# A change to a kernel

A Trainium2 kernel in Tile. Each change is traced through the code before it is run; then its result is given, and at the end why.

## The inputs

From the reference program:

~~~python
D_MODEL = 1024
BATCH = 1
SEQ = 256
DEPTH = 2
N_META = 16
D_MIX = D_MODEL
ATTN_WIDTH = D_MIX // 2
CONV_CH = D_MIX - ATTN_WIDTH
N_ATTN_HEADS = 4
V_HEAD_DIM = ATTN_WIDTH // N_ATTN_HEADS
HEAD_DIM = V_HEAD_DIM // 2
QK_WIDTH = N_ATTN_HEADS * 2 * HEAD_DIM
IN_WIDTH = 2 * QK_WIDTH + ATTN_WIDTH + 2 * CONV_CH
CONV_WIDTH = 31
D_FF = -(-8 * D_MODEL // (3 * 256)) * 256
ROPE_THETA = 10000.0
Q_BLOCK = 128
NORM_EPS = 1e-5
DEPTH_2 = 1
GDN_HEADS = 8
GDN_DK = 128
GDN_DV = 128
GDN_CONV = 4
GDN_CHUNK = 64
DIL_PATTERN = ((128, 1), (512, 4), (2048, 16))
DIL_HEADS_PER_GROUP = 4
DIL_HD = 128
DIL_BLOCK = 128
N_EXPERTS = 64
TOP_K = 8
N_GROUPS = 8
TOPK_GROUPS = 4
D_EXPERT = 256
D_SHARED = 256
ROUTE_SCALE = 2.5
MOE_TOKEN_BLOCK = 512
EPS = 1e-6
GDN_QK_W = GDN_HEADS * GDN_DK
GDN_V_W = GDN_HEADS * GDN_DV
N_DIL_GROUPS = len(DIL_PATTERN)
DIL_HEADS = N_DIL_GROUPS * DIL_HEADS_PER_GROUP
DIL_W = DIL_HEADS * DIL_HD
DIL_OUT_W = DIL_HEADS_PER_GROUP * DIL_HD
def setup_inputs(seed=0):
    out = dict(first_inputs(seed))
    for name, value in second_inputs(seed + 1).items():
        if name != "x":
            out[name + "_2"] = value
    return out
def setup_inputs(seed=0):
    import zlib
    import numpy as np
    out = dict(_drawn_inputs(seed))
    spreads = {}
    factors = {'gdn_norm_g_2': 3.454, 'dil_q_norm_g_2': 6.506, 'dil_k_norm_g_2': 4.086}
    for name, (base, spread) in spreads.items():
        noise = np.random.default_rng([zlib.crc32(name.encode()), seed]).standard_normal(out[name].shape)
        drawn = base * np.exp(spread * noise) if base else spread * noise
        out[name] = __import__('jax').numpy.asarray(drawn.astype(out[name].dtype))
    for name, factor in factors.items():
        out[name] = (out[name] * factor).astype(out[name].dtype)
    return out
~~~

## The kernel

This version passes the check below. Parts that the changes do not touch are left out, as marked.

~~~python
import math
from contextlib import ExitStack
import numpy as np
import concourse.bass as bass
import concourse.tile as tile
from concourse import mybir
from concourse._compat import with_exitstack
F32 = mybir.dt.float32
F32R = mybir.dt.float32r
I32 = mybir.dt.int32
AF = mybir.ActivationFunctionType
OP = mybir.AluOpType
NM, S, D = 16, 256, 1024
T = NM + S
QT = ((0, 16), (16, 128), (144, 128))
KC = D // 128
# ... lines 17 to 26 left out
AHEAD = 5
PR0 = 9
ORDER = ("svacpnwwww", "svacpnwwww")
GQ, GK, GV, GZ, GB, DQ, DK, DV, GA, GBB = 0, 1024, 2048, 3072, 4096, 4112, 5648, 7184, 8720, 9744
BIG = 1e6
LEAD = 6
MANY = {128: 4, 64: 22, 32: 32}
RANK = {128: LEAD, 64: LEAD + MANY[128], 32: 64 - MANY[32]}
CAP = np.array([64] * LEAD + [c for c, n in MANY.items() for _ in range(n)])
# ... lines 36 to 41 stand in the diff
    a = np.arange(128)
    c0, c1, c2, c3 = {}, {}, {}, {}
    c0["ident"] = np.eye(128)
    c0["ones"] = np.ones((128, 128))
    c0["triu"] = (a[:, None] <= a[None, :])
    p = np.zeros((128, 128))
    for m in range(128):
        if m % 64 < 32:
# ... lines 50 to 70 left out
    c3["slot"] = np.tile(np.arange(128)[None, :] + 1 - BIG, (128, 1))
# ... lines 72 to 74 left out
    for n, v in (("keyc", key), ("row", e), ("cap", CAP)):
# ... lines 76 to 85 left out
def dap(src, off, dims):
    return bass.AP(tensor=src.tensor, offset=src.offset + off, ap=dims)
def body(tc, I, out, dbg=None, stages=("b1", "mix", "moe")):
    ctx = ExitStack()
    with ctx:
        K(ctx, tc, I, out, dbg or {}).run(stages)
class K:
    def __init__(s, ctx, tc, I, out, dbg):
        s.ctx, s.tc, s.nc, s.I, s.out, s.dbg = ctx, tc, tc.nc, I, out, dbg
        nc = tc.nc
        s.nraw, s.nhi, s.late = 3, 3, False
        s.V, s.A, s.PE, s.G, s.SP = nc.vector, nc.scalar, nc.tensor, nc.gpsimd, nc.sync
        s.cp = ctx.enter_context(tc.tile_pool(name="cp", bufs=1))
        s.wp = ctx.enter_context(tc.tile_pool(name="wp", bufs=1))
        s.hp = ctx.enter_context(tc.tile_pool(name="hp", bufs=1))
        s.bp_ = [ctx.enter_context(ExitStack()) for _ in range(2)]
        s.bp = [e.enter_context(tc.tile_pool(name="bp" + n, bufs=1, side=n, reuse_waits="tile"))
                for e, n in zip(s.bp_, ("left", "right"))]
        s.xp = {}
        s.pp_ = ctx.enter_context(ExitStack())
        s.pp = s.pp_.enter_context(tc.tile_pool(name="pp", bufs=1, space=bass.MemoryType.PSUM))
# ... lines 107 to 113 left out
    def mm(s):
        return s.pm() if s.late else s.pp.tile([128, 512], F32, name="mm", bufs=3)
    def ax(s):
        return s.pm() if s.late else s.pp.tile([128, 512], F32, name="ax", bufs=3)
    def dx(s):
        return s.pp.tile([128, 512], F32, name="dx", bufs=2)
    def consts(s, pool, i):
        arr, off = BLOBS[i]
        t = pool.tile([128, arr.shape[1]], F32, name=f"blob{i}")
        s.SP.dma_start(t, s.I[f"blob{i}"])
        return {k: t[:, o:o + n] for k, (o, n) in off.items()}
    def weights(s, src, r0, nk, c0, split=True, ld=None):
        with s.tc.high_priority(offset=PRI):
            ld = ld or src.ap[-2][0]
            raw = s.wp.tile([128, 8, 256], F32, name="raw", bufs=s.nraw)
            s.SP.dma_start(raw[:, :nk], dap(src, r0 * ld + c0, [[ld, 128], [128 * ld, nk], [1, 256]]))
            if not split:
                return raw
            hi = s.wp.tile([128, 8, 256], F32R, name="hi", bufs=s.nhi)
            lo = s.wp.tile([128, 8, 256], F32R, name="lo", bufs=s.nhi)
            h2 = (nk + 1) // 2
            for a, b in ((0, h2), (h2, nk)):
                s.A.copy(hi[:, a:b], raw[:, a:b])
                s.V.tensor_tensor(lo[:, a:b], raw[:, a:b], hi[:, a:b].bitcast(F32), op=OP.subtract)
            return hi, lo
    def mm3(s, ps, w, k, c, x, kx, t0, n, start, stop):
        a, b = w[0][:, k, c:c + 128], w[1][:, k, c:c + 128]
        xh, xl = x[0][:, kx, t0:t0 + n], x[1][:, kx, t0:t0 + n]
        s.PE.matmul(ps[:, :n], a, xh, start=start, stop=False)
        s.PE.matmul(ps[:, :n], a, xl, start=False, stop=False)
        s.PE.matmul(ps[:, :n], b, xh, start=False, stop=stop)
    def block2(s, wb, x, t0, n, bank=None):
        bank = bank or s.mm
        ps = [bank(), bank()]
        tot, i = sum(nk for _, nk, _ in wb), 0
        for w, nk, k0 in wb:
            for k in range(nk):
                for p, c in zip(ps, (0, 128)):
                    s.mm3(p, w, k, c, x, k0 + k, t0, n, i == 0, i == tot - 1)
                i += 1
        return ps
    def tok2(s, w, x):
        ps = [s.mm(), s.mm()]
        for k in range(KC):
            for i, p in enumerate(ps):
# ... lines 159 to 163 left out
        return ps
    def rsqrt(s, out, in_, eps, scale):
        s.A.activation(out, in_, AF.Sqrt, bias=eps[:out.shape[0]], scale=scale)
        s.V.reciprocal(out, out)
    def columns(s, pool, to, names, eng, **kw):
        n = sum(r for _, r in names)
        pv = pool.tile([128, 128], F32, name="pv_" + names[0][0], **kw)
        po, o = {}, 0
        for nme, r in names:
            eng.dma_start(pv[o:o + r, :], dap(s.I[nme], 0, [[128, r], [1, 128]]))
# ... lines 174 to 176 left out
        s.PE.transpose(t[:, :n], pv[:n], s.C["ident"][:n, :n])
# ... lines 178 to 180 left out
    def run(s, stages):
        s.moe_next = "moe" in stages
        tc, cp, V = s.tc, s.cp, s.V
        with tc.high_priority(offset=FIRST):
            s.C = s.consts(cp, 0)
        s.eps5 = cp.tile([128, 1], F32, name="eps5")
        V.memset(s.eps5, 1e-5)
        s.eps6 = cp.tile([128, 1], F32, name="eps6")
        V.memset(s.eps6, 1e-6)
        if "b1" in stages:
            with tc.tile_pool(name="ap1", bufs=1, side="right") as s.ap:
                s.first_block()
        elif "mix" in stages:
            s.h = s.hp.tile([128, KC, T], F32, name="h", bufs=2)
            s.SP.dma_start(s.h, s.I["h_in"])
        if "h" in s.dbg:
            s.SP.dma_start(s.dbg["h"], s.h[:, :, NM:])
        if "mix" in stages:
            with tc.tile_pool(name="ap2", bufs=1, side="right", reuse_waits="tile") as s.ap:
                s.mixer()
        elif "moe" in stages:
            s.mod = cp.tile([128, 6, KC], F32, name="mod")
            s.SP.dma_start(s.mod, s.I["mod_in"])
            s.gf = cp.tile([128, KC], F32, name="gf")
            s.SP.dma_start(s.gf, s.I["gf_in"])
            s.xm = s.hp.tile([128, KC, T], F32, name="xm", tag="h", bufs=2)[:, :, :S]
            s.SP.dma_start(s.xm, s.I["xm_in"])
            with tc.tile_pool(name="ap2", bufs=1, side="right", reuse_waits="tile") as s.ap:
# ... lines 209 to 212 left out
        if "moe" in stages:
# ... lines 214 to 217 left out
            s.pp = s.ctx.enter_context(tc.tile_pool(name="pq", bufs=1, space=bass.MemoryType.PSUM, reuse_waits="tile"))
            s.ap = s.ctx.enter_context(tc.tile_pool(name="ap3", bufs=1, side="right", reuse_waits="tile"))
            s.moe()
    def norm_in(s, h, g, t0, n):
        ap, A, V = s.ap, s.A, s.V
# ... lines 223 to 235 left out
        with s.tc.high_priority(offset=200):
            s.rsqrt(r[:, sl], ss[:, :n], s.eps5, 1.0 / D)
        return (xh, xl), r
    def first_params(s):
        I, V, A, PE, ap, ident = s.I, s.V, s.A, s.PE, s.ap, s.C["ident"]
        cwr = ap.tile([124, 2, 128], F32, name="cwr", tag="sq", bufs=3)
        for l in range(2):
            s.G.dma_start(cwr[:, l, :], dap(I["conv_w"], l * CW * 512, [[128, 124], [1, 128]]))
        cw = ap.tile([128, 2, 124], F32, name="cw")
        t = s.ax()
        for l in range(2):
            PE.transpose(t[:, l * 124:(l + 1) * 124], cwr[:, l, :], ident[:124, :124])
        V.tensor_scalar(cw.rearrange("p a b -> p (a b)"), t[:, :248], 0.5, None, op0=OP.mult)
        lamv = ap.tile([128, 4, 2, 64], F32, name="lamv", tag="vf", bufs=2)
        for i, nme in enumerate(("lam_q1", "lam_k1", "lam_q2", "lam_k2")):
            s.G.dma_start(lamv[:, i], dap(I[nme], 0, [[0, 128], [64, 2], [1, 64]]))
# ... lines 252 to 263 left out
    def first_block(s):
        nc, I, V, A, PE, SP, ap, cp = s.nc, s.I, s.V, s.A, s.PE, s.SP, s.ap, s.cp
        C, ident = dict(s.C), s.C["ident"]
        xin = s.big(0, F32, (2, D))
        xm = s.big(1, F32, (D,))[:NM]
        with s.tc.high_priority(offset=FIRST):
            for o in range(0, D, D // 2):
                SP.dma_start(xin[:, :, o:o + D // 2], dap(I["x"], o, [[D, 128], [128 * D, 2], [1, D // 2]]))
            SP.dma_start(xm, I["meta_tokens"])
            P = s.columns(ap, ap, (("norm1_g", 16), ("b_glu", 16)), SP, tag="scr", bufs=3)
        h = s.hp.tile([128, KC, T], F32, name="h", bufs=2)
        for k in range(KC):
            p = s.ax()
            ks = slice(k * 128, (k + 1) * 128)
            PE.transpose(p[:, 0:NM], xm[:, ks], ident[:NM, :NM])
            for i in range(2):
                PE.transpose(p[:, NM + i * 128:NM + (i + 1) * 128], xin[:, i, ks], ident)
            V.tensor_copy(h[:, k], p[:, :T])
        s.scr, s.row = dict(tag="scr", bufs=3), dict(tag="qraw", bufs=2)
        s.nsq = dict(tag="sq", bufs=3)
        for l in range(2):
# ... lines 285 to 299 left out
            acc = sub(s1, nz, 4)
# ... lines 301 to 320 left out
            for i, (t0, n) in enumerate(((tq, nq), (0, T))):
# ... lines 322 to 324 left out
                for b in range(2):
                    w = s.weights(w_in, 0, 8, 512 * i + 256 * b)
                    for j, p in enumerate(s.block2([(w, 8, 0)], x, t0, n)):
                        raw = ap.tile([128, T], F32, name="qraw", bufs=2)
# ... lines 329 to 379 left out
                at = [s.ap.tile([128, KC * T], F32, name="at", tag=t) for t in ("xl", "xh")]
# ... lines 381 to 498 left out
            ps = [(s.mm, s.mm, s.mm, s.dx, s.dx, s.ax)[j]() for j in range(AHEAD)]
# ... lines 500 to 530 left out
            for b in range(4):
                ws = [(s.weights(I["w_down"][l], k0 * 128, nk, 256 * b), nk, k0) for k0, nk in ((0, 8), (8, 8), (16, 6))]
# ... lines 533 to 539 left out
    def ada(s):
        I, V, A, ap = s.I, s.V, s.A, s.ap
# ... lines 542 to 547 left out
        s.mod = s.cp.tile([128, 6, KC], F32, name="mod")
        s.nada = 0
    def ada_parts(s, n, ws=()):
        V, A, PE, ap = s.V, s.A, s.PE, s.ap
        mod = s.mod.rearrange("p a b -> p (a b)")
        for i in range(s.nada, s.nada + n):
# ... lines 554 to 559 left out
            row = ap.tile([128, 256], F32, name="adarow", **s.row)
# ... lines 561 to 565 left out
    def ada_ahead(s, n):
        ws = []
        for i in range(s.nada, s.nada + n):
            w = s.ap.tile([128, KC, 256], F32, name="wada", tag=("xh", "xl")[len(ws) % 2])
            src = s.I["w_ada_2"][0]
# ... lines 571 to 574 left out
    def mix_begin(s):
        P, V, cp = s.P2, s.V, s.cp
# ... lines 577 to 581 left out
        A, PE, hs = s.A, s.PE, slice(NM, T)
# ... lines 583 to 587 left out
    def mixer(s):
        nc, I, V, A, PE, SP, ap, cp = s.nc, s.I, s.V, s.A, s.PE, s.SP, s.ap, s.cp
        s.C2 = s.consts(ap, 2)
        C, C2, ident = s.C, s.C2, s.C["ident"]
# ... lines 592 to 599 left out
        P, mod, h = s.P2, s.mod, s.h
# ... lines 601 to 609 left out
        with s.tc.high_priority(offset=PRI):
# ... lines 611 to 617 left out
        xh = ap.tile([128, KC, S], F32R, name="hh")
        xl = ap.tile([128, KC, S], F32R, name="hl")
        x = (xh, xl)
        for k in range(KC):
# ... lines 622 to 624 left out
            last = V.scalar_tensor_tensor(xl[:, k], t, mod[:, 0, k:k + 1], xh[:, k].bitcast(F32), op0=OP.add, op1=OP.subtract)
# ... lines 626 to 652 left out
        V.tensor_tensor(yb[1], ybf, yb[0].bitcast(F32), op=OP.subtract)
# ... lines 654 to 666 left out
        for b in range(4):
            sg = []
# ... lines 669 to 702 left out
    def gdn_scalars(s, x, w_in):
        I, V, A, PE, ap = s.I, s.V, s.A, s.PE, s.ap
        raw = ap.tile([128, KC, 16], F32, name="wba", tag="scr", bufs=3)
        hi = ap.tile([128, KC, 16], F32R, name="wbah", tag="scr", bufs=3)
# ... lines 707 to 710 left out
        V.tensor_tensor(lo, raw, hi.bitcast(F32), op=OP.subtract)
# ... lines 712 to 728 left out
        V.tensor_scalar(beta, beta, 1.0, None, op0=OP.add)
# ... lines 730 to 733 left out
        V.tensor_scalar(g, g, 0.0, None, op0=OP.max)
        V.tensor_scalar(u, e, 1.0, None, op0=OP.add)
        V.scalar_tensor_tensor(e, u, -1.0, e, op0=OP.add, op1=OP.subtract)
        V.tensor_tensor(g, g, e, op=OP.subtract)
        A.activation(u, u, AF.Ln)
        V.tensor_tensor(g, g, u, op=OP.add)
# ... lines 740 to 751 left out
    def gdn_in(s, x, w_in, grp):
        V, A, PE, ap, C = s.V, s.A, s.PE, s.ap, s.C
# ... lines 754 to 760 left out
        for kind, c0 in enumerate((GK, GV, GQ)):
            for b in range(HG // 2):
                w = s.weights(w_in, 0, 8, c0 + 128 * h0 + 256 * b)
                for j, p in enumerate(s.block2([(w, 8, 0)], x, 0, S)):
                    hd = 2 * b + j
                    ct = (c0 // 128) + h0 + hd
                    acc = ap.tile([128, S], F32, name="cacc", tag="sc", bufs=6)
# ... lines 768 to 782 left out
    def gdn(s, pre, grp, ypre):
        V, A, PE, ap = s.V, s.A, s.PE, s.ap
        C, C2, ident = s.C, s.C2, s.C["ident"]
# ... lines 786 to 796 left out
        for c in range(2):
# ... lines 798 to 800 left out
            for hd in range(HG):
                PE.transpose(p[:, 128 * hd:128 * hd + 128], kf[:, hd, cs], ident)
# ... lines 803 to 806 left out
        for c in range(2):
# ... lines 808 to 810 left out
            V.tensor_tensor(kn[:, c], p3, rk[:, c, :, None].to_broadcast([128, HG, 128]), op=OP.mult)
            V.tensor_tensor(kb[:, c], kn[:, c], per(gs["beta"], c), op=OP.mult)
            p = s.ax()
            for hd in range(HG):
                PE.transpose(p[:, 128 * hd:128 * hd + 128], vf[:, hd, cs], ident)
            V.tensor_tensor(vb[:, c], p.rearrange("p (a b) -> p a b", b=128), per(gs["beta"], c), op=OP.mult)
            p = s.ax()
            for hd in range(HG):
                PE.transpose(p[:, 128 * hd:128 * hd + 128], kb[:, c, hd], ident)
            A.copy(qkb[:, :, c, 1, :], p.rearrange("p (a b) -> p a b", b=128))
# ... lines 821 to 825 left out
        for c in range(2):
            dt = ap.tile([128, HG, 128], F32, name="DT", tag="wT")
            p = s.ax()
            for hd in range(HG):
                PE.matmul(p[:, 128 * hd:128 * hd + 128], gs["g"][:, c, h0 + hd:h0 + hd + 1].to_broadcast([128, 128]),
# ... lines 831 to 835 left out
            for hd in range(HG):
                p = s.ax()
                PE.matmul(p[:, :256], kf[:, hd, 128 * c:128 * c + 128], qkb[:, hd, c], start=True, stop=True)
                V.scalar_tensor_tensor(AQ[:, 2 * hd + c], p[:, :256].rearrange("p (a b) -> p a b", a=2),
                                       rk[:, c, hd:hd + 1], dt[:, hd:hd + 1, :].to_broadcast([128, 2, 128]),
# ... lines 841 to 846 left out
        for lev in (1, 2, 4, 8, 16):
# ... lines 848 to 854 left out
            V.tensor_tensor(U, v3(p), C2[f"lev{lev}"][:, None, :].to_broadcast([128, NU, 32]), op=OP.mult)
            if lev == 1:
                V.tensor_tensor(X, eye[:, None, :].to_broadcast([128, NU, 32]), U, op=OP.subtract)
# ... lines 858 to 866 left out
        G = s.G
        G.memset(inv, 0.0)
        Y, X64 = inv[:, :, :128], inv[:64, :, 128:]
        for q in range(4):
            r = slice(32 * q, 32 * q + 32)
            A.copy(Y[r, :, r], Yp[r])
# ... lines 873 to 875 left out
        for b in range(2):
# ... lines 877 to 885 left out
            if b == 0:
                for u in range(NU):
                    PE.matmul(pu[ri, 32 * u:32 * u + 32], Yp[ri, u], U[ri, u], start=True, stop=True)
                A.copy(X64[0:32, :, 0:32], X[0:32])
                A.copy(X64[32:64, :, 32:64], X[32:64])
# ... lines 891 to 897 left out
        A.copy(U2[hi_], v3(p, 64)[hi_])
# ... lines 899 to 909 left out
        A.copy(u1, b3(p))
# ... lines 911 to 914 left out
        A.copy(st, b3(p))
# ... lines 916 to 919 left out
        A.copy(o[:, 0], b3(p))
# ... lines 921 to 924 left out
        A.activation(wT, b3(p), AF.Copy, scale=-1.0)
# ... lines 926 to 930 left out
        for hd in range(HG):
# ... lines 932 to 934 left out
            A.copy(vn[:, hd], p[:, :128])
# ... lines 936 to 947 left out
        V.tensor_tensor(so, so, rq, op=OP.mult)
        for c in range(2):
            V.tensor_tensor(o[:, c], o[:, c], so[:, c, :, None].to_broadcast([128, HG, 128]), op=OP.mult)
            p = s.ax()
            for hd in range(HG):
                PE.transpose(p[:, 128 * hd:128 * hd + 128], o[:, c, hd], ident)
            A.activation(ypre[:, hsl, 128 * c:128 * c + 128], b3(p), AF.Copy, scale=s.P2["gdn_norm_g_2"])
    def dilated(s, x, w_in, pair, yb):
        nc, I, V, A, PE, ap = s.nc, s.I, s.V, s.A, s.PE, s.ap
        C2, ident = s.C2, s.C["ident"]
# ... lines 958 to 960 left out
        for kind, (c0, dst) in enumerate(((DK, kf), (DQ, qf), (DV, None))):
            for g in range(3):
                w = s.weights(w_in, 0, 8, c0 + 512 * g + 256 * pair)
                for i, p in enumerate(s.tok2(w, x)):
                    if kind == 2:
                        A.copy(vt[:, g, i], p[:, :256])
# ... lines 967 to 974 left out
                    V.tensor_tensor(tk, p3, ss[:, :, None].to_broadcast([128, 2, 128]), op=OP.mult)
                    pt = s.dx()
                    for j in range(2):
                        PE.transpose(pt[:, 128 * j:128 * j + 128], tk[:, j], ident)
# ... lines 979 to 981 left out
        for j in range(2):
            for i in range(2):
# ... lines 984 to 986 left out
                ps = [s.dx() for _ in range(i + 1)]
                for g in range(3):
                    o = g * nk
                    PE.matmul(ps[o // 512][:, o % 512:o % 512 + nk], qf[:, g, j, 128 * i:128 * i + 128],
                              kf[:, g, j, :nk], start=True, stop=True)
                mk = C2["dil"]
                if i:
                    V.tensor_tensor_reduce(pr[:, :512], ps[0], mk[:, :512], 1.0, -3e38, OP.add, OP.max, st[:, 0:1])
                    V.tensor_tensor_reduce(pr[:, 512:], ps[1][:, :256], mk[:, 512:], 1.0, st[:, 0:1], OP.add, OP.max,
                                           st[:, 1:2])
                else:
                    V.tensor_tensor_reduce(pr[:, :384].rearrange("p (a b) -> p a b", a=3),
                                           ps[0][:, :384].rearrange("p (a b) -> p a b", a=3),
# ... lines 1000 to 1002 left out
                A.activation(pr[:, :3 * nk], pr[:, :3 * nk], AF.Exp, bias=st[:, 2:3], accum_out=st[:, 3:4])
                V.reciprocal(st[:, 3:4], st[:, 3:4])
                pT = ap.tile([128, 768], F32, name="dpT", tag="dpT", bufs=1)
                for o in range(0, 3 * nk, 512):
                    n = min(512, 3 * nk - o)
                    p = s.dx()
                    for b in range(0, n, 128):
                        PE.transpose(p[:, b:b + 128], pr[:, o + b:o + b + 128], ident)
                    A.copy(pT[:, o:o + n], p[:, :n])
# ... lines 1012 to 1018 left out
        for i in range(2):
            p = s.dx()
            for j in range(2):
                PE.transpose(p[:, 128 * j:128 * j + 128], yt[:, i, j], ident)
            A.copy(yb[:, 2 * pair:2 * pair + 2, 128 * i:128 * i + 128], p[:, :256].rearrange("p (a b) -> p a b", a=2))
    def score_begin(s):
        ap, PE = s.ap, s.PE
        s.C3 = s.consts(s.cp, 3)
        s.wr = [ap.tile([128, 4, 64], F32, name="wr", tag="sc", bufs=6) for _ in range(2)]
        for i, w in enumerate(s.wr):
            s.SP.dma_start(w, dap(s.I["w_router_2"], 512 * 64 * i, [[64, 128], [128 * 64, 4], [1, 64]]))
        s.rb = s.cp.tile([128, 64], F32, name="rb")
        s.SP.dma_start(s.rb, dap(s.I["router_bias_2"], 0, [[0, 128], [1, 64]]))
        p = s.ax()
        for k in range(KC):
            PE.matmul(p[:, :64], s.mod[:, 3, k:k + 1].to_broadcast([128, 128]), s.wr[k // 4][:, k % 4],
                      start=(k == 0), stop=(k == KC - 1))
# ... lines 1036 to 1042 stand in the diff
        sq = ap.tile([128, S], F32, name="msq", tag="sc", bufs=6)
        A.activation(sq, xm[:, k], AF.Square)
        for i, p in enumerate(s.sst):
            PE.matmul(p[:, 0:1], sq[:, 128 * i:128 * i + 128], s.C["ones"][:, 0:1], start=(k == 0), stop=(k == KC - 1))
        xg = s.xg[:, k]
        A.activation(xg, xm[:, k], AF.Copy, scale=s.gf[:, k:k + 1])
        for i, p in enumerate(s.lg):
            PE.matmul(p[:, :64], xg[:, 128 * i:128 * i + 128], s.wr[k // 4][:, k % 4], start=(k == 0),
# ... lines 1051 to 1057 stand in the diff
        s.sc = s.cp.tile([128, 2, 64], F32, name="scores")
        for i in range(2):
            last = V.scalar_tensor_tensor(s.sc[:, i], s.lg[i][:, :64], rt[:, i:i + 1], s.br, op0=OP.mult, op1=OP.add)
        s.scored = A.activation(s.sc, s.sc, AF.Sigmoid)
        s.h2t = s.hp.tile([128, KC, T], F32, name="h2t", tag="h", bufs=2)
        s.h2t = s.h2t.rearrange("p a b -> p (a b)")[:, :2 * D].rearrange("p (a b) -> p a b", a=2)
        for b, bank in ((0, s.mm), (1, s.ax)):
            for i in range(2):
                p = bank() if i or not b else s.mm()
                for j in range(4):
                    PE.transpose(p[:, 128 * j:128 * j + 128], s.xg[:, 4 * b + j, 128 * i:128 * i + 128], s.C["ident"])
                js = slice(512 * b, 512 * b + 512)
                with s.tc.issue_after(last.ins):
                    V.scalar_tensor_tensor(s.h2t[:, i, js], p, rt[:, i:i + 1], s.b2[:, js], op0=OP.mult, op1=OP.add)
        with s.tc.issue_after(s.scored.ins):
            A.activation(s.cp.tile([128, 1], F32, name="early"), s.eps6, AF.Silu)
    def pm(s):
        return s.pp.tile([128, 512], F32, name="pm", bufs=4)
    def accbank(s, i):
        return s.pp.tile([128, 512], F32, name=f"acc{i}")
    def moe(s):
        nc, I, V, A, PE, SP, ap, cp, tc = s.nc, s.I, s.V, s.A, s.PE, s.SP, s.ap, s.cp, s.tc
# ... lines 1080 to 1092 stand in the diff
        hth = ap.tile([128, 2, 8, 128], F32R, name="hth")
        htl = ap.tile([128, 2, 8, 128], F32R, name="htl")
        for b in range(2):
            for i in range(2):
                src = s.h2t[:, i, 512 * b:512 * b + 512].rearrange("p (q k) -> p k q", k=8)
                A.copy(hth[:, i, :, 64 * b:64 * b + 64], src)
                V.tensor_tensor(htl[:, i, :, 64 * b:64 * b + 64], src, hth[:, i, :, 64 * b:64 * b + 64].bitcast(F32),
                                op=OP.subtract)
        s.ht = (hth, htl)
        with tc.high_priority(offset=PRI):
            cw = s.parts_of(s.cw[:, :, :LEAD], "cwp")
            g = s.gather([(64, pos[:, :, i:i + 2], cw[:, :, i:i + 2]) for i in (0, 2)])
            s.order()
        at, lead, ready = dict(RANK), [(i, i + 2) for i in range(4, LEAD, 2)], [(ws[:2], g[0]), (ws[2:], g[1])]
        n = len(PASSES)
        for j, c in enumerate(PASSES):
            if j % 2 == 0:
                more = []
                for c2 in PASSES[j + 2:j + 4]:
                    if lead:
                        a, b = lead.pop(0)
                        with tc.high_priority(offset=EARLY):
                            more.append((s.load(range(a, b)), (c2, pos[:, :, a:b], cw[:, :, a:b])))
                        continue
                    r = at[c2]
                    at[c2] = e = r + 128 // c2
# ... lines 1119 to 1134 stand in the diff
        res = s.hp.tile([128, KC, T], F32, name="res", tag="h", bufs=2)
        res = res.rearrange("p a b -> p (a b)")[:, :2 * D].rearrange("p (a b) -> p a b", a=2)
        for j in range(2):
            js = slice(512 * j, 512 * j + 512)
            A.copy(res[:, 0, js], s.acc[0][j])
            V.tensor_copy(res[:, 1, js], s.acc[1][j])
            for i in range(2):
                s.store(res, i, j)
        s.overflow(res)
    def store(s, res, i, j):
        s.SP.dma_start(dap(s.out, 128 * i * D + 512 * j, [[D, 128], [1, 512]]), res[:, i, 512 * j:512 * j + 512])
    def spread(s, i, bank, to):
        for b in range(2):
            p = bank()
            for j in range(4):
                s.PE.matmul(p[:, 128 * j:128 * j + 128], s.mod[:, i, 4 * b + j:4 * b + j + 1].to_broadcast([128, 128]),
                            s.C["ident"], start=True, stop=True)
            s.A.copy(to[:, 512 * b:512 * b + 512], p)
        return to
    def residual(s):
        s.acc = [[s.accbank(2 * i + j) for j in range(2)] for i in range(2)]
        for i in range(2):
            for j in range(2):
                for k in range(4):
                    s.PE.matmul(s.acc[i][j][:, 128 * k:128 * k + 128], s.xm[:, 4 * j + k, 128 * i:128 * i + 128],
                                s.C["ident"], start=(k == 0), stop=False)
    def route(s, sc, rb):
        V, PE, ap, C, C3 = s.V, s.PE, s.ap, s.C, s.C3
# ... lines 1163 to 1166 left out
        V.tensor_tensor(sel2, sc, rb[:, None, :].to_broadcast([128, 2, 64]), op=OP.add)
# ... lines 1168 to 1172 left out
        a = gsc[:, :, None, :].to_broadcast([128, 2, 8, 8])
        b = gsc[:, :, :, None].to_broadcast([128, 2, 8, 8])
        V.tensor_tensor(gt, a, b, op=OP.is_equal)
        V.tensor_tensor(gt.rearrange("p a b c -> p a (b c)"), gt.rearrange("p a b c -> p a (b c)"),
                        C3["tri8"][:, None, :].to_broadcast([128, 2, 64]), op=OP.mult)
        V.tensor_tensor(srt, a, b, op=OP.is_gt)
        V.tensor_tensor(gt, gt, srt, op=OP.add)
        V.tensor_reduce(gsc, gt, axis=mybir.AxisListType.X, op=OP.add)
        V.tensor_scalar(gsc, gsc, -3.0, 0.0, op0=OP.add, op1=OP.max)
        V.scalar_tensor_tensor(sel, gsc[:, :, :, None].to_broadcast([128, 2, 8, 8]), NEG, sel, op0=OP.mult, op1=OP.add)
# ... lines 1183 to 1187 left out
        V.tensor_tensor(M, rep, sel2, op=OP.not_equal)
        cw = ap.tile([128, 2, 64], F32, name="cwt")
        V.tensor_tensor(cw, sc, M, op=OP.mult)
        sm = ap.tile([128, 2], F32, name="sm")
        V.tensor_reduce(sm, cw, axis=mybir.AxisListType.X, op=OP.add)
        V.reciprocal(sm, sm)
        V.tensor_scalar(sm, sm, 2.5, None, op0=OP.mult)
        V.tensor_tensor(cw, cw, sm[:, :, None].to_broadcast([128, 2, 64]), op=OP.mult)
# ... lines 1196 to 1198 left out
    def places(s, M, n, ps):
        V, PE, C = s.V, s.PE, s.C
        pos = s.ap.tile([128, 2, n], F32, name=f"pos{n}")
        for i, p in enumerate(ps):
# ... lines 1203 to 1207 left out
    def order(s):
        V, A, PE, ap, C, C3, M = s.V, s.A, s.PE, s.ap, s.C, s.C3, s.M
        bank = s.pm()
# ... lines 1211 to 1224 left out
        V.tensor_scalar(P, C3["slot"][:64, :64], st[:, 2:3], None, op0=OP.is_equal)
        PE.matmul(t, C3["row"][:64], P, start=True, stop=True)
        s.ids = ap.tile([1, 64], I32, name="ids")
        V.tensor_copy(s.ids, t)
        Ms = ap.tile([128, 2, 64], F32, name="Ms", tag="hp", bufs=2)
        for src in (M, s.cw):
            for i in range(2):
                PE.transpose(bank[:64, 128 * i:128 * i + 128], src[:, i], C["ident"])
            sT = ap.tile([64, 256], F32, name="osT", tag="sil", bufs=2)
            A.copy(sT, bank[:64, :256])
# ... lines 1235 to 1237 left out
            if src is M:
                A.copy(Ms, got)
# ... lines 1240 to 1242 left out
    def wtile(s, tag):
        if tag == "h":
            return s.hp.tile([128, KC, T], F32, name="we", tag=tag, bufs=2).rearrange("p a b -> p (a b)")[:, :2048]
        pool, n = (s.xp[tag], 3) if tag in s.xp else (s.ap, 1) if tag == "xc" else (s.wp, 3)
        return pool.tile([128, 2048], F32, name="we", tag=tag, bufs=n)
    def load(s, es, tag=None):
        I, SP = s.I, s.SP
        out = [[] for _ in es]
        for n, k in (("gate", 8), ("up", 8), ("down", 2)):
            for e, ts in zip(es, out):
                s.nw = getattr(s, "nw", -1) + 1
                i = s.nw - len(RING0)
# ... lines 1255 to 1261 stand in the diff
                    src = src.rearrange("(p k) f -> p k f", k=k)
                d = SP.dma_start(t, src)
# ... lines 1264 to 1283 stand in the diff
            for j in range(2):
                for k in range(KC):
                    PE.matmul(p[:, 256 * j:256 * j + 256], w[:, k, 128 * j:128 * j + 128], h2[:, k],
                              start=(k == 0), stop=(k == KC - 1))
            p = p.rearrange("p (a b) -> p a b", a=2)
            if m:
# ... lines 1290 to 1302 stand in the diff
        s.V.tensor_tensor(t[:, :, :, 1], cw, t[:, :, :, 0].bitcast(F32), op=OP.subtract)
        return t
    def last_on(s, eng):
        e = eng.engine
        return next(i for i in reversed(s.nc.cur_bb.bb.instructions) if i.engine == e)
    def gather(s, parts):
        return s.gather_end(s.gather_begin(parts))
    def gather_begin(s, parts):
        V, PE, ap = s.V, s.PE, s.ap
        oh = ap.tile([128, 2, 256], F32R, name="oh", tag="oh", bufs=2)
        for ps, (c, pos, _) in enumerate(parts):
            ne = 128 // c
            V.tensor_tensor(oh[:, :, 128 * ps:128 * ps + 128].rearrange("p a (b c) -> p a b c", c=c),
                            pos[:, :, :, None].to_broadcast([128, 2, ne, c]),
                            s.C3["slot"][:, None, None, :c].to_broadcast([128, 2, ne, c]), op=OP.is_equal)
        xT = ap.tile([128, 8, 256], F32, name="xT")
        s.gather_rows(oh, xT, 0, 4)
        return oh, xT, parts
    def gather_end(s, g):
        oh, xT, parts = g
        s.gather_rows(oh, xT, 4, 8)
        return [(c, cw, oh, xT, 128 * ps) for ps, (c, _, cw) in enumerate(parts)]
    def gather_rows(s, oh, xT, a, b):
        for k in range(a, b, 2):
            p = s.pm()
            for kk in range(2):
                for i in range(2):
                    for h in range(2):
                        s.PE.matmul(p[:, 256 * kk:256 * kk + 256], s.ht[h][:, i, k + kk], oh[:, i],
                                    start=(i == 0 and h == 0), stop=(i == 1 and h == 1))
            s.A.copy(xT[:, k:k + 2], p.rearrange("p (a b) -> p a b", a=2))
    def slots(s, part):
        V, A, PE, ap = s.V, s.A, s.PE, s.ap
        c, cw, oh, _, o = part
        ne = 128 // c
        p = s.pm()
        for i in range(2):
            PE.matmul(p[:, 256:256 + 2 * ne], oh[:, i, o:o + 128], cw[:, i].rearrange("p a b -> p (a b)"),
                      start=(i == 0), stop=(i == 1))
        for i in range(2):
            PE.matmul(p[:, 128 * i:128 * i + 128], oh[:, i, o:o + 128], s.identr, start=True, stop=True)
        ohT = ap.tile([128, 256], F32R, name="ohT", bufs=2)
        A.copy(ohT, p[:, :256])
        cs = ap.tile([128, 1], F32, name="cs", bufs=2)
        for e in range(ne):
# ... lines 1348 to 1354 stand in the diff
        ne = 128 // c
        segs = [slice(c * e, c * e + c) for e in range(ne)]
        ohT, cs = s.slots(part)
        gu = s.pm()
        for m in range(2):
            for k in range(8):
                for w, sg in zip(ws, segs):
                    mm = PE.matmul(gu[sg, 256 * m:256 * m + 256], xT[:, k, o + sg.start:o + sg.stop], w[m][:, k],
                                   start=(k == 0), stop=(k == 7))
# ... lines 1364 to 1374 stand in the diff
        V.scalar_tensor_tensor(hp.rearrange("p k q -> p q k"), sil.rearrange("p (q k) -> p q k", k=2), cs,
                               gu[:, 256:].rearrange("p (q k) -> p q k", k=2), op0=OP.mult, op1=OP.mult)
        p = s.pm()
        for k in range(2):
            tr = PE.transpose(p[:, 128 * k:128 * k + 128], hp[:, k], ident)
        hT = ap.tile([128, 2, 128], F32, name="hT", bufs=2)
# ... lines 1381 to 1386 stand in the diff
                for w, sg in zip(ws, segs):
                    PE.matmul(py[sg], hT[:, k, sg], w[2][:, k, 512 * j:512 * j + 512], start=(k == 0),
                              stop=(k == 1))
            yh = ap.tile([128, 512], F32R, name="yh", bufs=2)
            yl = ap.tile([128, 512], F32R, name="yl", bufs=2)
            y = ap.tile([128, 512], F32, name="y", bufs=2)
            V.tensor_tensor(y, py, s.gt2[:, 512 * j:512 * j + 512], op=OP.mult)
            A.copy(yh, y)
            V.tensor_tensor(yl, y, yh.bitcast(F32), op=OP.subtract)
            s.ys.append((j, ohT, yh, yl, last))
        return g
    def add_up(s, ys=None):
        if ys is None:
            ys, s.ys = s.ys, []
        for j, ohT, yh, yl, fin in ys:
            for i in range(2):
                oT = ohT[:, 128 * i:128 * i + 128]
                s.PE.matmul(s.acc[i][j], oT, yh, start=False, stop=False)
                s.PE.matmul(s.acc[i][j], oT, yl, start=False, stop=fin)
    def further(s):
        V, A, PE, ap, C3, C, st = s.V, s.A, s.PE, s.ap, s.C3, s.C, s.st
        p = s.pm()
        PE.matmul(p[:64, 0:1], s.P, st[:, 0:1], start=True, stop=True)
        PE.matmul(p[:64, 1:2], s.P, C3["row"][:64], start=True, stop=True)
# ... lines 1411 to 1415 left out
        p = s.pm()
# ... lines 1417 to 1422 left out
        it = ap.tile([64, 2, 64], F32, name="fit", tag="sil", bufs=2)
# ... lines 1424 to 1428 left out
        p = s.pm()
        PE.matmul(p[:, 0:64], st[:, 1:2].to_broadcast([64, 128]), it[:, 0], start=True, stop=True)
        PE.matmul(p[:, 64:128], C3["row"][:64].to_broadcast([64, 128]), it[:, 0], start=True, stop=True)
# ... lines 1432 to 1436 left out
        V, ap = s.V, s.ap
        eq = ap.tile([128, 64], F32, name="peq")
        V.tensor_scalar(eq, s.C3["slot"][:, :64], r, None, op0=OP.is_equal)
# ... lines 1440 to 1445 left out
        V.tensor_scalar(po, po, move, None, op0=OP.subtract)
    def overflow(s, res):
        nc, V, A, PE, ap, tc, SP, I = s.nc, s.V, s.A, s.PE, s.ap, s.tc, s.SP, s.I
        ident = s.C["ident"]
# ... lines 1450 to 1452 left out
        with tc.For_i(0, n, 1):
            oneh = ap.tile([128, 64], F32, name="voneh")
            V.tensor_scalar(oneh, s.C3["slot"][:, :64], cnt, None, op0=OP.is_equal)
# ... lines 1456 to 1466 left out
            w = s.load([rv], "raw")[0]
            oh = ap.tile([128, 2, 64], F32, name="voh", tag="oh", bufs=2)
            V.tensor_tensor(oh, po.to_broadcast([128, 2, 64]), s.C3["slot"][:, None, :64].to_broadcast([128, 2, 64]),
                            op=OP.is_equal)
            p = s.pm()
            for k in range(8):
                for i in range(2):
                    for h in range(2):
                        PE.matmul(p[:, 64 * k:64 * k + 64], s.ht[h][:, i, k].bitcast(F32), oh[:, i],
                                  start=(i == 0 and h == 0), stop=(i == 1 and h == 1))
            xT = ap.tile([128, 8, 64], F32, name="vxT", tag="xT")
            A.copy(xT, p.rearrange("p (a b) -> p a b", a=8))
            p = s.pm()
            for i in range(2):
                PE.matmul(p[:64, 256:257], oh[:, i], co[:, i], start=(i == 0), stop=(i == 1))
            for i in range(2):
                PE.transpose(p[:64, 128 * i:128 * i + 128], oh[:, i], ident)
            ohT = ap.tile([64, 256], F32, name="vohT", tag="ohT", bufs=2)
            A.copy(ohT, p[:64, :256])
            cs = ap.tile([64, 1], F32, name="vcs")
            V.tensor_copy(cs, p[:64, 256:257])
            gu = s.pm()
# ... lines 1489 to 1491 left out
            sil = ap.tile([64, 256], F32, name="vsil", tag="sil", bufs=2)
            A.activation(sil, gu[:64, :256], AF.Silu)
            hp = ap.tile([64, 2, 128], F32, name="vhp", tag="hp", bufs=2)
            V.scalar_tensor_tensor(hp.rearrange("p k q -> p q k"), sil.rearrange("p (q k) -> p q k", k=2), cs,
                                   gu[:64, 256:].rearrange("p (q k) -> p q k", k=2), op0=OP.mult, op1=OP.mult)
            p = s.pm()
            for k in range(2):
                PE.transpose(p[:, 64 * k:64 * k + 64], hp[:, k], ident[:64, :64])
            hT = ap.tile([128, 2, 64], F32, name="vhT", tag="hT", bufs=2)
            A.copy(hT, p[:, :128].rearrange("p (a b) -> p a b", a=2))
            for j in range(2):
                js = slice(512 * j, 512 * j + 512)
                py = s.pm()
# ... lines 1505 to 1507 left out
                A.copy(y, py[:64])
                for i in range(2):
                    p = s.pm()
                    PE.matmul(p, ohT[:, 128 * i:128 * i + 128], y, start=True, stop=True)
                    t = ap.tile([128, 512], F32, name="fin", tag="yh", bufs=2)
                    V.tensor_tensor(t, p, s.gt2[:, js], op=OP.mult)
# ... lines 1514 to 1520 left out
def kernel(**inputs):
# ... lines 1522 to 1525 left out
    arrays.update({f"blob{i}": b for i, (b, _) in enumerate(BLOBS)})
# ... lines 1527 to 1533 left out
~~~

## The check

Each version is built for the chip and then run in the instruction-level simulator with its race detector on. The run must end, and the outputs must be finite and agree with the reference within bounds. A version can fail by a data race, a semaphore race, a deadlock, NaN or inf, wrong values, a read of memory that it has not written, or a refusal by the build. The simulator fills memory that was never written with NaN and refuses most reads of bytes that still belong to an earlier tile. Tile gives a tile its slot at its first write; tiles of one tag take their slots in the order in which the code first writes them, while other ready work may be reordered; a deadlock over slots is found when the kernel is built.

## Change 1, to the kernel above

~~~diff
--- before.py
+++ after.py
@@ -36,6 +36,7 @@
 PASSES = (64,) * (LEAD // 2) + (32, 64, 128, 64, 32, 64) * 3 + (32, 64, 128, 32, 64)
 RING = ("xa",) * 3 + ("raw",) * 3 + ("hi",) * 3 + ("lo",) * 3 + ("xb",) * 3 + ("xc",)
 RING0 = RING + ("h", "h")
+SHARED = 8
 HG = 4
 def blobs():
     f = np.float32
@@ -1036,7 +1037,7 @@
         s.br = s.cp.tile([128, 64], F32, name="br")
         s.A.copy(s.br, p[:, :64])
         s.b2 = s.spread(3, s.ax, ap.tile([128, D], F32, name="b2", tag="hl"))
-        s.xg = s.wp.tile([128, KC, S], F32, name="xg", tag="raw", bufs=s.nraw)
+        s.xg = ap.tile([128, KC, S], F32, name="xg", tag="hh")
         s.lg, s.sst = (s.dx(), s.dx()), (s.ax(), s.ax())
     def score_tile(s, xm, k):
         ap, A, PE = s.ap, s.A, s.PE
@@ -1051,7 +1052,7 @@
                       stop=(k == KC - 1))
     def scores(s):
         V, A, PE = s.V, s.A, s.PE
-        s.rt = rt = s.cp.tile([128, 2], F32, name="rt")
+        rt = s.cp.tile([128, 2], F32, name="rt")
         for i in range(2):
             A.activation(rt[:, i:i + 1], s.sst[i][:, 0:1], AF.Sqrt, bias=s.eps6, scale=1.0 / D)
         V.reciprocal(rt, rt)
@@ -1080,13 +1081,11 @@
         C, C3, ident = s.C, s.C3, s.C["ident"]
         s.sent, s.ys = [], []
         with tc.high_priority(offset=EARLY):
-            sh = s.load(["sh"])[0]
             ws = s.load([0, 1]) + s.load([2, 3])
         s.gt2 = s.spread(5, s.pm, ap.tile([128, D], F32, name="gt2"))
         s.identr = ap.tile([128, 128], F32R, name="identr")
         A.copy(s.identr, ident)
         s.residual()
-        sg = s.shared_in(*sh)
         with tc.high_priority(offset=2 * PRI):
             s.route(s.sc, s.rb)
             pos = s.places(s.M, LEAD, [s.pm()[:, :LEAD] for _ in range(2)])
@@ -1119,16 +1118,12 @@
                     with tc.issue_after(s.sent[-2].ins):
                         regs = [SP.value_load(s.ids[0:1, i:i + 1], min_val=0, max_val=63) for i in range(r, e)]
                     more.append((s.load(regs), (c2, s.pos[:, :, r:e], s.cws[:, :, r:e])))
-            w, part = ready[j % 2]
-            following = None
-            if j % 2:
-                if more:
-                    following = lambda: s.gather([p for _, p in more])
-            else:
-                following = None
-            g = s.expert_pass(w, part, j + 1 == n, following, down=(lambda: s.shared_out(sg, sh[2])) if j == 0 else None)
-            if j % 2:
-                ready = [(w, p) for (w, _), p in zip(more, g or ())]
+            if j == SHARED:
+                s.shared(*s.load(["sh"])[0])
+            (w, part), after = ready[j % 2], j % 2 and more
+            g = s.expert_pass(w, part, j + 1 == n, [p for _, p in more] if after else ())
+            if after:
+                ready = [(w, p) for (w, _), p in zip(more, g)]
             if j == 14:
                 s.further()
         s.add_up()
@@ -1255,7 +1250,8 @@
                 t = s.wtile(tag or (RING0[s.nw] if i < 0 else RING[i % len(RING)])).rearrange("p (k f) -> p k f", k=k)
                 if isinstance(e, str):
                     f = 2048 // k
-                    src = dap(I[f"w_sh_{n}_2"], 0, [[f, 128], [128 * f, k], [1, f]])
+                    src = dap(I[f"w_sh_{n}_2"], 0, [[8 * f, 128], [f, 8], [1, f]] if k == 8 else
+                              [[f, 128], [128 * f, k], [1, f]])
                 else:
                     w = I[f"w_exp_{n}_2"][0]
                     src = w[e] if isinstance(e, int) else w[bass.ds(e, 1)].rearrange("o a b -> (o a) b")
@@ -1264,20 +1260,19 @@
                 ts.append(t)
         s.sent.append(d)
         return out
-    def shared_in(s, wsg, wsu, wsd):
-        V, A, PE, G, ap = s.V, s.A, s.PE, s.G, s.ap
-        p = s.pm()
-        for i in range(2):
-            PE.matmul(p[:, 128 * i:128 * i + 128], s.rt[:, i:i + 1].to_broadcast([128, 128]), s.C["ident"],
-                      start=True, stop=True)
-        row = ap.tile([128, S], F32, name="rrow", tag="sil", bufs=2)
-        A.copy(row, p[:, :S])
-        h2 = s.xg
-        for k in range(KC):
-            G.tensor_tensor(h2[:, k], h2[:, k], row, op=OP.mult)
-            A.activation(h2[:, k], h2[:, k], AF.Identity, bias=s.mod[:, 3, k:k + 1])
-        for k in range(2):
-            G.tensor_tensor(wsd[:, k], wsd[:, k], s.gt2, op=OP.mult)
+    def shared(s, wsg, wsu, wsd):
+        V, A, PE, ap = s.V, s.A, s.PE, s.ap
+        h2 = s.hp.tile([128, KC, T], F32, name="h2", tag="h", bufs=2)[:, :, :S]
+        for k in range(0, KC, 2):
+            ps = [s.pm(), s.pm()]
+            for p, t in zip(ps, s.ht):
+                for kk in range(2):
+                    for i in range(2):
+                        PE.transpose(p[:, 256 * kk + 128 * i:256 * kk + 128 * i + 128], t[:, i, k + kk].bitcast(F32),
+                                     s.C["ident"])
+            ps = [p.rearrange("p (a b) -> p a b", a=2) for p in ps]
+            A.copy(h2[:, k:k + 2], ps[0])
+            V.tensor_tensor(h2[:, k:k + 2], ps[1], h2[:, k:k + 2], op=OP.add)
         sg = ap.tile([128, 2, S], F32, name="shg", tag="y", bufs=2)
         for m, w in enumerate((wsg, wsu)):
             p = s.pm()
@@ -1290,13 +1285,13 @@
                 V.tensor_tensor(sg, p, sg, op=OP.mult)
             else:
                 A.activation(sg, p, AF.Silu)
-        return sg
-    def shared_out(s, sg, wsd):
+        for k in range(2):
+            V.tensor_tensor(wsd[:, k], wsd[:, k], s.gt2, op=OP.mult)
         for i in range(2):
             for j in range(2):
                 for k in range(2):
-                    s.PE.matmul(s.acc[i][j], sg[:, k, 128 * i:128 * i + 128], wsd[:, k, 512 * j:512 * j + 512],
-                                start=False, stop=False)
+                    PE.matmul(s.acc[i][j], sg[:, k, 128 * i:128 * i + 128], wsd[:, k, 512 * j:512 * j + 512],
+                              start=False, stop=False)
     def parts_of(s, cw, name):
         t = s.ap.tile([128, 2, cw.shape[2], 2], F32R, name=name)
         s.A.copy(t[:, :, :, 0], cw)
@@ -1348,7 +1343,7 @@
             sg = slice(c * e, c * e + c)
             V.tensor_reduce(cs[sg], p[sg, 256 + 2 * e:258 + 2 * e], axis=mybir.AxisListType.X, op=OP.add)
         return ohT, cs
-    def expert_pass(s, ws, part, last, following, down=None):
+    def expert_pass(s, ws, part, last, following):
         V, A, PE, ap, tc = s.V, s.A, s.PE, s.ap, s.tc
         ident = s.C["ident"]
         c, _, _, xT, o = part
@@ -1364,11 +1359,9 @@
         g = None
         ys, s.ys = s.ys, []
         with tc.issue_after(mm.ins):
-            if down:
-                down()
             s.add_up(ys[:1])
             if following:
-                g = following()
+                g = s.gather_begin(following)
         sil = ap.tile([128, 256], F32, name="sil", bufs=2)
         A.activation(sil, gu[:, :256], AF.Silu)
         hp = ap.tile([128, 2, 128], F32, name="hp", bufs=2)
@@ -1381,6 +1374,8 @@
         A.copy(hT, p[:, :256].rearrange("p (a b) -> p a b", a=2))
         with tc.issue_after(tr.ins):
             s.add_up(ys[1:])
+            if following:
+                g = s.gather_end(g)
         for j in range(2):
             py = s.pm()
             for k in range(2):
~~~

### Trace

1. Diff in order.
   - Adds `SHARED = 8`.
   - `xg` moves from `wp` tag "raw" to `ap` tag "hh".
   - `s.rt` becomes a local `rt`.
   - In `moe`, the first `load(["sh"])` and the `shared_in` call are removed.
   - The pass loop gains `if j == SHARED: s.shared(*s.load(["sh"])[0])`, and `following` becomes a list.
   - The DRAM pattern for the shared gate and up weights changes to row 8p+k.
   - `shared_in` and `shared_out` merge into `shared`. It uses tag "h" for `h2`, tag "pm" (4 banks) and tag "y".
   - `expert_pass` splits the gather into `gather_begin` and `gather_end`.

2. `xg` in "hh". The mixer's `xh` is `[128, KC, S]` F32R, which is 8·256·4 = 8192 bytes per partition, and the new F32 `xg` is the same size. Does `xg` outlive `ap2`? Its printed readers are now the `lg` matmuls in `score_tile` and the transposes in `scores`, where `s.b2`, another tile of the same pool, is also read. The old reader in `moe`, `h2 = s.xg`, is gone. Every slice `xg[:, k]` is written by `A.activation(xg, xm[:, k], AF.Copy, ...)` before it is read. The place of `score_begin` relative to the last use of `x` is left out. `b2` already takes over `xl` there by tag "hl", and `mm3` reads `xh` and `xl` together, so the printed lines show no new fault.

3. `rt` local. The removed `shared_in` was the only printed reader of `s.rt` outside `scores`. Closed.

4. Layout of the shared weights. `hth[:, i, :, 64b:64b+64]` takes `(q k) -> p k q` of half b, so feature 512b+8q+k sits at column 64b+q of chunk k, which makes the feature 8p+k. The new source `[[8*f, 128], [f, 8], [1, f]]` puts row 8p+k at partition p, chunk k. They agree. For down, k=2 and f=1024: row 128k+p meets `sg[:, k]`, whose partition p is hidden unit 128k+p. They agree.

5. Operands in `shared`. The transposes give `[feature, token]` blocks in columns 256kk+128i, at most 512 columns, one bank. `A.copy` takes hi from PSUM, and `V.tensor_tensor` adds one PSUM and one SBUF operand; the Trainium skill's PSUM page allows at most one PSUM tensor input on VectorE. The `wsd` scaling is SBUF only. The final matmuls use `start=False` onto `acc`, which `residual` opened with `start=(k == 0)` and the last pass closes. Legal.

6. Tag "h" (2 slots). In `moe` the holders are `xm` and `h2t`, then two ring tiles, then `h2`, then `res`. The initial ring has 18 entries: nw 0-5 for experts 0,1, nw 6-11 for 2,3, nw 12-17 for 4,5. So the two "h" weights (nw 16 and 17) are the down tiles of experts 4,5, which pass 2 uses. By pass 8 they can be free. Closed.

7. Split gather. Does `gather_begin` overwrite the only `xT` under its reader? It is emitted after the `gu` matmuls of the same pass, the last readers of the old `xT`, and `slots` reads `oh` earlier (2 slots). The "pm" sequence is gu, two gather banks, transpose bank, two gather banks, then `py`; each gather bank is emptied by `A.copy`. `after = j % 2 and more` is false on even passes and when `more` is empty. Closed.

8. Ring slots for the shared weights. A load counts `s.nw` up once per tile, and beyond 18 uses `RING[(nw - 18) % 16]`: three slots each for xa, raw, hi, lo, xb, one for xc. The tiles per pass are 6 for c=64, 12 for c=32 and 3 for c=128. With PASSES = 64,64,64,32,64,128,64,32,64,32,64,128,...:
   - pass 0-2: nw 0-17
   - pass 3: 18-29
   - pass 4: 30-35
   - pass 5: 36-38
   - pass 6: 39-44
   - pass 7: 45-56
   - pass 8: 57-62
   - pass 9: 63-74
   - At j=8 (even) the loop first loads pass 10 (75-80) and pass 11 (81-83).
   - Then `load(["sh"])` takes 84, 85, 86.

9. Which slot does tile 84 need? (84−18) % 16 = 66 % 16 = 2, the third xa. Tiles 82, 83, 84 are the xa round; the round before is nw 66, 67, 68. In pass 9 the order is four gates 63-66, four ups 67-70, four downs 71-74. So the previous xa holders are gate 3, up 0 and up 1 of pass 9. All three must be released before 82, 83 and 84 can all be written, and the tag is written in code order with 84 last. The shared gate therefore needs pass 9's `gu` matmuls to have finished. Tiles 85 and 86 are raw, replacing 69 and 70, also ups of pass 9.

10. Can pass 9 run before `shared`? `shared` is emitted before pass 8. After its eight transpose banks it takes `p = s.pm()`, and the first write of that tile is `PE.matmul(p[:, 256 * j:...], w[:, k, ...], h2[:, k], ...)` with w = `wsg`, tile 84. Pass 8's `slots` bank and `gu`, and all of pass 9's banks, are later tiles of the same tag "pm". Tiles of one tag are first written in code order, so neither pass 8 nor pass 9 may first write a "pm" bank until the shared matmul has been issued. Pass 9's `gu` is such a bank.

11. Could reordering free it? Other ready work may move, but the chain runs through two tags: sh gate → xa slot → release of pass 9's gate 3, up 0, up 1 → pass 9's `gu` → "pm" order → the shared matmul → sh gate. No link can move ahead. `accbank` names are separate and do not help.

12. Does the first trip show the same knot in ordinary passes? Pass 8's tiles 57-62 replace 41-46, which belong to passes 6 and 7, both earlier in the code. Loads for passes 10 and 11 wait on passes 8 and 9, but nothing before passes 8 and 9 consumes them. Only the shared load is consumed ahead of the passes that free its slots. In the old code `sh` was nw 0-2, in slots that no later pass had to free.

13. Weighing. Layout, operands, `xg`, `h2` and the gather split close on the printed lines. The slot cycle at j=8 follows from the counts on every schedule, independent of timing, and is met while the kernel is built. The forecast is a deadlock over slots; the remaining doubt is whether the builder holds the "pm" order as strictly as the stated rule.

Verdict before the run: it deadlocks (chance of passing: 20 in 100).

### Result

The version deadlocked.

~~~text
DeadlockException: Deadlock detected!
Tile oh_15250 (needed by I-15251, InstTensorTensor from kernel.py::1310) is waiting for a slot of tag 'oh' (without tag= or offset=, a tile's tag is its name) of pool 'ap3' (bufs=2); all of that tag's slots are held by oh_14564, oh_14961.
Tile we_14397 (needed by I-14398, InstDMACopy from kernel.py::1259) is waiting for a slot of tag 'hi' of pool 'wp' (bufs=3); all of that tag's slots are held by we_14329, we_14331, we_14395.
Tile we_14698 (needed by I-14699, InstDMACopy from kernel.py::1259) is waiting for a slot of tag 'raw' of pool 'wp' (bufs=3); all of that tag's slots are held by we_14389, we_14391, we_14393.
If the tiles on a line above must be live at the same time, raise bufs= for their tag or give some of them another tag.
  line 1525, in kernel: with tile.TileContext(nc, schedule_with_timeline_sim=True) as tc:
~~~

## Trying a fix

Steps 9 to 11 found it. By step 8's count `we_14698` is likely tile 85, kept out by `raw` holders 69 to 71 of pass 9; `we_14397` is likely 73, behind pass 8's gates in `hi`. The repair must emit `shared` after pass 9.

~~~diff
--- before.py
+++ after.py
@@ -1120,5 +1120,7 @@
                     more.append((s.load(regs), (c2, s.pos[:, :, r:e], s.cws[:, :, r:e])))
             if j == SHARED:
-                s.shared(*s.load(["sh"])[0])
+                sh = s.load(["sh"])[0]
+            if j == SHARED + 2:
+                s.shared(*sh)
             (w, part), after = ready[j % 2], j % 2 and more
             g = s.expert_pass(w, part, j + 1 == n, [p for _, p in more] if after else ())
~~~

Tiles 84, 85 and 86 replace 68, 69 and 70, all of pass 9, now emitted ahead of every bank of `shared`. Tiles 87 to 104, loaded at j=10, feed only passes 12 and 13, so `shared` waits on none of them. `h2` finds an `h` slot freed by pass 2, and `res` comes later. The added entry of `s.sent` only shifts `issue_after` edges to earlier-emitted loads. A numeric fault hidden by the deadlock is the main risk. Chance of passing: 80 in 100.

The patched version passed the check.

The run confirms that calling `shared` after pass 9 and before pass 10 removes the slot cycle; the patched version was not run on a chip. The patch cures the fault; it gives up shared work ahead of passes 8 and 9. "The repair must emit `shared` after pass 9" holds only while the load keeps its place in the code and its ring slots, and `shared` keeps its "pm" banks. The entry of `s.sent` comes from change 1, not from the patch. With it the `issue_after` edges of passes 12 and 13 go to the loads of pass 11 and of the shared weights, where they would go to those of passes 10 and 11 without it. Mapping message names to tiles rests on counts.

## Why change 1 failed

A load into a full ring waits for the last reader of the tile it replaces. If its own consumer is emitted before that reader and both first write banks of one tag, neither can start: the stated rule fixes first writes within a tag in code order. Before the change, `sh` was loaded ahead of all the experts, so no pass had to free its slots, and `shared_in` ran before the first pass.

On a chip. The build stops while the instructions are being ordered, so no program exists and nothing reaches a chip.

The trace in hindsight. Steps 8 to 11 decided it: the ring counts, the tags of tiles 84 to 86, and the "pm" order that holds passes 8 and 9 behind `shared`.

Step 9 followed the xa link of tile 84 and also gave the raw link of 85 and 86, which is the one the message prints. The message adds a link that was not traced: pass 9's own load waits for hi slots held in part by pass 8.

Step 13's doubt about how strictly the "pm" order is held is settled in outcome, though the message names no pm tile. Step 2 rested on left-out lines, and the stop during the build left it and steps 4 and 5 untested in the simulator; the patched version keeps those lines and passed the check.

To carry over. When a load is inserted into a rotating ring of slots, count which earlier tiles its slots belong to, and check that their last reader does not wait for the new load's consumer, be it through the first-write order of a shared tag or through data. Where the wait is through the first-write order of a shared tag, emitting that reader first is the plain way to break it.
